# Down projection's seven-product units: one weight sum moved to an accumulating DMA, with the unit's piece order and the row-form schedule changed to match

A Trainium2 kernel in raw Bass, reviewed for correctness before it was run.

## The reference

~~~python
import jax, jax.numpy as jnp
from jax import lax
import numpy as np
D_MODEL = 2048
BATCH = 1
SEQ = 256
DEPTH = 1
N_ATTN_HEADS = 8
HEAD_DIM = 128
ATTN_WIDTH = N_ATTN_HEADS * HEAD_DIM
POOL_WIDTH = D_MODEL - ATTN_WIDTH
POOL_WINDOWS = (2, 4, 8, 16)
N_POOL_GROUPS = len(POOL_WINDOWS)
POOL_GROUP_DIM = POOL_WIDTH // N_POOL_GROUPS
MIX_WIDTH = ATTN_WIDTH + POOL_WIDTH
IN_PROJ_WIDTH = 3 * ATTN_WIDTH + POOL_WIDTH
MOBA_BLOCK = 256
MOBA_TOPK = 3
Q_CHUNK = 32
ROT_DIM = HEAD_DIM // 4
ROPE_THETA = 500000.0
D_FF = 5632
EPS = 1e-6
NEG_INF = -1e30
MAX_POS_OFFSET = 1024
kernel_name = "hymba_moba_pool_macaron_layer"
def rmsnorm(x, gain):
    xf = x.astype(jnp.float32)
    inv = lax.rsqrt(jnp.mean(xf * xf, axis=-1, keepdims=True) + EPS)
    return (xf * inv * gain.astype(jnp.float32)).astype(x.dtype)
def swiglu(h, w_gate, w_up, w_down):
    return (jax.nn.silu(h @ w_gate) * (h @ w_up)) @ w_down
def partial_rope(x, positions):
    inv_freq = ROPE_THETA ** (-jnp.arange(0, ROT_DIM, 2, dtype=jnp.float32) / ROT_DIM)
    ang = positions.astype(jnp.float32)[:, None, :, None] * inv_freq
    cos, sin = jnp.cos(ang), jnp.sin(ang)
    xr = x[..., :ROT_DIM].astype(jnp.float32)
    x1, x2 = xr[..., :ROT_DIM // 2], xr[..., ROT_DIM // 2:]
    rot = jnp.concatenate([x1 * cos - x2 * sin, x2 * cos + x1 * sin], axis=-1).astype(x.dtype)
    return jnp.concatenate([rot, x[..., ROT_DIM:]], axis=-1)
def moba_attention(q, k, v):
    B, H, S, Dh = q.shape
    nb = -(-S // MOBA_BLOCK)
    s_pad = nb * MOBA_BLOCK
    pad = ((0, 0), (0, 0), (0, s_pad - S), (0, 0))
    kb = jnp.pad(k, pad).reshape(B, H, nb, MOBA_BLOCK, Dh)
    vb = jnp.pad(v, pad).reshape(B, H, nb, MOBA_BLOCK, Dh)
    k_mean = jnp.mean(kb.astype(jnp.float32), axis=3)
    topk = min(MOBA_TOPK, nb)
    scale = HEAD_DIM ** -0.5
    n_chunks = S // Q_CHUNK
    q_chunks = q.reshape(B, H, n_chunks, Q_CHUNK, Dh).transpose(2, 0, 1, 3, 4)
    b_idx = jnp.arange(B)[:, None, None, None]
    h_idx = jnp.arange(H)[None, :, None, None]
    block_ids = jnp.arange(nb)
    def chunk_attn(args):
        c, qc = args
        q_start = c * Q_CHUNK
        qblk = q_start // MOBA_BLOCK
        gate = jnp.einsum('bhqd,bhnd->bhqn', qc.astype(jnp.float32), k_mean)
        gate = jnp.where(block_ids < qblk, gate, NEG_INF)
        _, sel = lax.top_k(gate, topk)
        sel_valid = sel < qblk
        k_sel = kb[b_idx, h_idx, sel]
        v_sel = vb[b_idx, h_idx, sel]
        s_sel = jnp.einsum('bhqd,bhqjpd->bhqjp', qc, k_sel).astype(jnp.float32) * scale
        s_sel = jnp.where(sel_valid[..., None], s_sel, NEG_INF).reshape(B, H, Q_CHUNK, topk * MOBA_BLOCK)
        k_own = lax.dynamic_index_in_dim(kb, qblk, axis=2, keepdims=False)
        v_own = lax.dynamic_index_in_dim(vb, qblk, axis=2, keepdims=False)
        s_own = jnp.einsum('bhqd,bhpd->bhqp', qc, k_own).astype(jnp.float32) * scale
        q_pos = q_start + jnp.arange(Q_CHUNK)
        k_pos = qblk * MOBA_BLOCK + jnp.arange(MOBA_BLOCK)
        s_own = jnp.where(k_pos[None, :] <= q_pos[:, None], s_own, NEG_INF)
        p = jax.nn.softmax(jnp.concatenate([s_sel, s_own], axis=-1), axis=-1)
        p_sel = p[..., :topk * MOBA_BLOCK].reshape(B, H, Q_CHUNK, topk, MOBA_BLOCK).astype(v.dtype)
        p_own = p[..., topk * MOBA_BLOCK:].astype(v.dtype)
        return (jnp.einsum('bhqjp,bhqjpd->bhqd', p_sel, v_sel)
                + jnp.einsum('bhqp,bhpd->bhqd', p_own, v_own))
    out = lax.map(chunk_attn, (jnp.arange(n_chunks), q_chunks))
    return out.transpose(1, 2, 0, 3, 4).reshape(B, H, S, Dh)
def multiscale_pool(u, pool_w, pool_scale):
    B, S, _ = u.shape
    ug = u.reshape(B, S, N_POOL_GROUPS, POOL_GROUP_DIM).astype(jnp.float32)
    csum = jnp.pad(jnp.cumsum(ug, axis=1), ((0, 0), (1, 0), (0, 0), (0, 0)))
    t = jnp.arange(S)
    windows = jnp.array(POOL_WINDOWS, dtype=jnp.int32)
    start = jnp.maximum(t[:, None] + 1 - windows[None, :], 0)
    count = (t[:, None] + 1 - start).astype(jnp.float32)
    g_idx = jnp.arange(N_POOL_GROUPS)[None, :]
    window_sum = csum[:, 1:] - csum[:, start, g_idx]
    pooled = (window_sum / count[None, :, :, None] - ug).astype(u.dtype)
    y = jnp.einsum('bsgc,gcd->bsgd', pooled, pool_w).reshape(B, S, POOL_WIDTH)
    return y * pool_scale
def setup_inputs(seed: int = 0) -> dict:
    key = jax.random.key(seed)
    ks = jax.random.split(key, 20)
    f32 = jnp.float32
    def normal(k, shape, fan_in):
        return jax.random.normal(k, shape, f32) * (fan_in ** -0.5)
    def gain(k, shape):
        return 1.0 + 0.02 * jax.random.normal(k, shape, f32)
    x = jax.random.normal(ks[0], (BATCH, SEQ, D_MODEL), f32)
    offsets = jax.random.randint(ks[1], (BATCH, 1), 0, MAX_POS_OFFSET, dtype=jnp.int32)
    positions = (jnp.arange(SEQ, dtype=jnp.int32)[None, :] + offsets).astype(jnp.int32)
    return {
        "x": x,
        "positions": positions,
        "norm_ffn1": gain(ks[2], (DEPTH, D_MODEL)),
        "w1_gate": normal(ks[3], (DEPTH, D_MODEL, D_FF), D_MODEL),
        "w1_up": normal(ks[4], (DEPTH, D_MODEL, D_FF), D_MODEL),
        "w1_down": normal(ks[5], (DEPTH, D_FF, D_MODEL), D_FF),
        "norm_mix": gain(ks[6], (DEPTH, D_MODEL)),
        "w_in": normal(ks[7], (DEPTH, D_MODEL, IN_PROJ_WIDTH), D_MODEL),
        "pool_w": normal(ks[8], (DEPTH, N_POOL_GROUPS, POOL_GROUP_DIM, POOL_GROUP_DIM), POOL_GROUP_DIM),
        "pool_scale": 1.0 + 0.1 * jax.random.normal(ks[9], (DEPTH, POOL_WIDTH), f32),
        "w_out": normal(ks[10], (DEPTH, MIX_WIDTH, D_MODEL), MIX_WIDTH),
        "norm_ffn2": gain(ks[11], (DEPTH, D_MODEL)),
        "w2_gate": normal(ks[12], (DEPTH, D_MODEL, D_FF), D_MODEL),
        "w2_up": normal(ks[13], (DEPTH, D_MODEL, D_FF), D_MODEL),
        "w2_down": normal(ks[14], (DEPTH, D_FF, D_MODEL), D_FF),
        "norm_final": gain(ks[15], (D_MODEL,)),
    }
def reference(x, positions, norm_ffn1, w1_gate, w1_up, w1_down, norm_mix, w_in, pool_w,
              pool_scale, w_out, norm_ffn2, w2_gate, w2_up, w2_down, norm_final):
    B, S, _ = x.shape
    for l in range(DEPTH):
        x = x + 0.5 * swiglu(rmsnorm(x, norm_ffn1[l]), w1_gate[l], w1_up[l], w1_down[l])
        h = rmsnorm(x, norm_mix[l])
        proj = h @ w_in[l]
        q, k, v, u = jnp.split(proj, [ATTN_WIDTH, 2 * ATTN_WIDTH, 3 * ATTN_WIDTH], axis=-1)
        to_heads = lambda t: t.reshape(B, S, N_ATTN_HEADS, HEAD_DIM).transpose(0, 2, 1, 3)
        q = partial_rope(to_heads(q), positions)
        k = partial_rope(to_heads(k), positions)
        attn = moba_attention(q, k, to_heads(v))
        attn = attn.transpose(0, 2, 1, 3).reshape(B, S, ATTN_WIDTH)
        pooled = multiscale_pool(u, pool_w[l], pool_scale[l])
        x = x + jnp.concatenate([attn, pooled], axis=-1) @ w_out[l]
        x = x + 0.5 * swiglu(rmsnorm(x, norm_ffn2[l]), w2_gate[l], w2_up[l], w2_down[l])
    return rmsnorm(x, norm_final)
_drawn_inputs = setup_inputs
def setup_inputs(seed=0):
    import zlib
    import numpy as np
    out = dict(_drawn_inputs(seed))
    spreads = {}
    factors = {'norm_ffn1': 6.471, 'norm_mix': 5.027, 'norm_ffn2': 8.0, 'norm_final': 2.747}
    for name, (base, spread) in spreads.items():
        noise = np.random.default_rng([zlib.crc32(name.encode()), seed]).standard_normal(out[name].shape)
        drawn = base * np.exp(spread * noise) if base else spread * noise
        out[name] = __import__('jax').numpy.asarray(drawn.astype(out[name].dtype))
    for name, factor in factors.items():
        out[name] = (out[name] * factor).astype(out[name].dtype)
    return out
~~~

## The kernel before

This version passed the check below.

Parts that the change does not touch are left out, as marked.

~~~python
from contextlib import ExitStack
import numpy as np
import concourse.bass as bass
from concourse import mybir
F32 = mybir.dt.float32
F32R = mybir.dt.float32r
I32 = mybir.dt.int32
ALU = mybir.AluOpType
ACT = mybir.ActivationFunctionType
AX_X = mybir.AxisListType.X
P = 128
D = 2048
S = 256
FF = 5632
HEADS = 8
HD = 128
AW = HEADS * HD
WINDOWS = (2, 4, 8, 16)
GROUPS = len(WINDOWS)
ROT = HD // 4
THETA = 500000.0
EPS = 1e-6
MASKED = -1e30
SCALE = HD ** -0.5
KT = D // P
FT = FF // P
SB = 4
QCOLS = SB * P
GATE_SBS = FF // QCOLS
PIECE_K = 2
SB_PIECES = KT // PIECE_K
BY_TILE = 2
TURNED_BY_PE = 6
GATE, UP = 0, 1
FIRST_ORDER = tuple((part, n) for n in range(TURNED_BY_PE) for part in (GATE, UP)) \
    + tuple((part, n) for part in (GATE, UP) for n in range(TURNED_BY_PE, SB_PIECES))
FIRST_GATE_END = 2 * TURNED_BY_PE + 2
FIRST_TURN_AT, FIRST_SQUARES = 6, 3
GROUP_COLS = 2 * P
RAW_SLOTS = 4
SPLIT_SLOTS = 4
TURN = 2 * RAW_SLOTS
PIECE = PIECE_K * QCOLS
ROW_BLOCKS = D // QCOLS
BLOCK_PIECES = FT // PIECE_K
ROW_PIECES = ROW_BLOCKS * BLOCK_PIECES
GATE_TURNS = 2 * GATE_SBS * SB_PIECES // TURN
FFN_TURNS = GATE_TURNS + ROW_PIECES // TURN
MID_TURNS = 12
MID_TURN = FFN_TURNS
MID_PIECES = MID_TURNS * TURN
FAST_SBS = GATE_SBS - 1
PAIRS = 3
ORDER = ("F0", "G8", "G10", "G12", "G14", "F1", "B0", "G6", "B1", "F3", "U6", "T1", "B21", "F2", "T2",
         "T4", "U8", "T3", "U10", "U12", "B22", "U14")
FAST_PIECES = len(ORDER)
GATE_PIECES = (GATE_SBS - FAST_SBS) * 2 * SB_PIECES + FAST_SBS * FAST_PIECES
UNITS, SECOND_UNITS = 8, 6
BESIDE_UNIT = (1, 1, 2, 1, 1, 1, 1, 2)
PAIR_ROWS = tuple((0, kc) for kc in range(8, 11)) + tuple((1, kc) for kc in range(4, 11))
UNIT_CHUNK = tuple(4 + i + sum(BESIDE_UNIT[:i]) for i in range(UNITS))
PAIR_CHUNKS = tuple((0, kc) for kc in range(4, 8)) \
    + tuple(chunk for i, n in enumerate(BESIDE_UNIT)
            for chunk in (("unit", i), *PAIR_ROWS[sum(BESIDE_UNIT[:i]):sum(BESIDE_UNIT[:i + 1])]))
ROW_CHUNKS = tuple((nb, kc) for nb in (2, 3) for kc in range(FT // 4))
SECOND_CHUNKS = tuple((2, kc) for kc in range(3, 7)) \
    + tuple(chunk for i in range(SECOND_UNITS)
            for chunk in (("second", i), (2, i + 7) if i < 4 else (3, i - 1))) \
    + tuple((3, kc) for kc in range(5, FT // 4))
def halves_of(chunks):
    return tuple((c, half) for c in chunks for half in range(2))
UNIT_PARTS = ((0, "F0"), (1, 0), (0, "F1"), (0, "F2"), (1, 1), (0, "F3"))
PAIR_PARTS = halves_of(range(4)) \
    + tuple((c + dc, part) for c, n in zip(UNIT_CHUNK, BESIDE_UNIT)
            for dc, part in UNIT_PARTS + ((2, 0), (2, 1)) * (n - 1))
ROW_PARTS = halves_of(range(22, 44))
SECOND_PARTS = halves_of(range(22, 26)) \
    + tuple((c + dc, part) for c in range(26, 26 + 2 * SECOND_UNITS, 2) for dc, part in UNIT_PARTS) \
    + halves_of(range(26 + 2 * SECOND_UNITS, 44))
DOWN_CHUNKS = (PAIR_CHUNKS + ROW_CHUNKS, PAIR_CHUNKS + SECOND_CHUNKS)
DOWN_PIECES = (PAIR_PARTS + ROW_PARTS, PAIR_PARTS + SECOND_PARTS)
DOWN_COUNT = tuple(len(pieces) for pieces in DOWN_PIECES)
DOWN_LAST = tuple(tuple(max(p for p, piece in enumerate(pieces) if piece[0] == c)
                        for c in range(44)) for pieces in DOWN_PIECES)
PAIR_PIECES = len(PAIR_PARTS)
SECOND_LAST = PAIR_PIECES + 8 + 6 * SECOND_UNITS
ROW_FORMS_AT = (5, 16, 30, 42)
ROW_LAST_H_AT = 18
ROW_P1_AT = (PAIR_PIECES - 2, SECOND_LAST - 2)
FOLD_AT = (PAIR_PIECES + 4, SECOND_LAST + 4)
BLOCK_ADDS = ({0: PAIR_PIECES, 1: PAIR_PIECES + 3, 2: PAIR_PIECES + BLOCK_PIECES + 3},
              {0: PAIR_PIECES, 1: PAIR_PIECES + 3, 2: SECOND_LAST + 3})
BLOCK_ENDS = ((PAIR_PIECES - 2, PAIR_PIECES, PAIR_PIECES + BLOCK_PIECES),
              (PAIR_PIECES - 2, PAIR_PIECES, SECOND_LAST))
BLOCK_TURNS_AT = (PAIR_PIECES + 8, PAIR_PIECES + 18, PAIR_PIECES + BLOCK_PIECES + 6)
BLOCK_FEEDS = (PAIR_PIECES + 17, PAIR_PIECES + BLOCK_PIECES + 5, PAIR_PIECES + BLOCK_PIECES + 15)
BLOCK_SQUARES = ((PAIR_PIECES + 9, PAIR_PIECES + 13, PAIR_PIECES + BLOCK_PIECES + 7),
                 (PAIR_PIECES + 9, PAIR_PIECES + 13, SECOND_LAST + 9))
BLOCK_GAINS = (SECOND_LAST + 8, SECOND_LAST + 9, SECOND_LAST + 10)
MID_FIRST = GATE_PIECES + DOWN_COUNT[0]
CHUNK_OF = {"F0": ("g1", 0), "F2": ("u1", 1), "F3": ("g1", 0), "G6": ("g1", 2), "U6": ("u1", 2),
# ... lines 102 to 105 left out
NARROW = ("F2", "B0", "B1")
SLOT_OF = {"g1": 0, "u2": 0, "u1": 1, "u3": 1, "g2": 2, "g0": 2, "g3": 3, "u0": 3}
SECOND = ("g0", "u0", "u2", "u3")
LOADS = (("g1", -6), ("g2", -2), ("u1", -1), ("g3", 0), ("g0", 3), ("u0", 5), ("u2", 10), ("u3", 14))
SUMS = ("t1_far", "t3_far", "t2_far", "t4_far", "t1", "t2", "t4")
SPLIT_BEFORE = {"t1_far": "F0", "t2_far": "F1", "t1": "B1", "t2": "T1", "t4": "B21"}
SUM_FOR = {"F1": "t3_far", "F3": "t4_far", "T1": "t1", "T2": "t2", "T4": "t4"}
# ... lines 113 to 117 left out
ROW_COLS = (0, 2 * AW, AW, QCOLS, AW + QCOLS, 2 * AW + QCOLS)
ROW_BANKS = (4, 6, 0, 2, 6, 0)
ROW_ORDER = tuple((b, kc) for kcs in ((0, 1, 2), (3,)) for b in (Q0, V0) for kc in kcs) \
    + tuple((b, kc) for b in (K0, Q1, K1, V1) for kc in range(4))
ROW_ENDS = (14, 16, 24, 32, 40, 48)
QK_BLOCKS, V_BLOCKS = (Q0, K0, Q1, K1), (V0, V1)
U_PIECES = 4
U_GROUPS = (3, 2, 1, 0)
U_BANKS = (6, 0, 6, 0)
U_READ_AT = tuple(U0 + U_PIECES * (j + 1) + 3 for j in range(GROUPS))
NEAR_AT = {65: 1, 67: 0}
ROTATE_AT = (18, 28, 36, 44)
ROW_AT = 40
W_BANKS = (4, 6, 4, 6)
W0_ORDER = (0, 1, 3, 2)
HEAD_STEP = 3
SCORES_AT, TURN_AT, VALUES_AT = 36, 39, 42
KEYS = ((0, P), (P, 3 * P))
MIX_AT, MIXED_AT = 67, 71
MIX_GROUPS, MIX_BANKS = (2, 3, 0, 1), (6, 0, 0, 2)
MIX_WEIGHTS_AT = (60, 61)
POOLED_AT = {67: (3, 2), 69: (1, 0)}
GATE_BANK, UP_BANK = 0, 2
BY_BLOCK = tuple((part, kc) for blocks in ((0, 1, 2), (3,)) for part in ("gate", "up")
                 for kc in blocks)
DOWN_BANKS = (0, 2, 0, 2)
SQUARE_AT, ADD_AT = 7, 3
TURN_H_AT, TURN_STEPS, SILU_AT = 4, 8, 12
EXCHANGED = 16 * 16
RESTORE_AT, RESTORES = 22, 4
FORMS_AT = 13
LAST_TURN_AT, LAST_FEED_AT = 4, 12
SQ = 32
TAIL_PIECES = 4
STORED = ((0, S, 1, 0), (QCOLS, 2 * QCOLS, 0, 1), (S, QCOLS, 2, 0), (3 * QCOLS, D, 3, 0),
          (2 * QCOLS, 3 * QCOLS, 0, 2))
SCALED_BY_ACT = (slice(QCOLS, 2 * QCOLS), slice(2 * QCOLS, 3 * QCOLS))
SCALED_BY_DVE = (slice(0, S), slice(S, QCOLS), slice(3 * QCOLS, D))
LAST_HALVES = (slice(3 * QCOLS, 3 * QCOLS + S), slice(3 * QCOLS + S, D))
ROOT_D = float(np.sqrt(D))
EARLY_MEAN_AT = SECOND_LAST + 11
TWO_PI = 2 * np.pi
PI_A = 6.28125
PI_B = float(np.float32(np.round((TWO_PI - PI_A) * 2.0 ** 20) / 2.0 ** 20))
PI_C = float(np.float32(TWO_PI - PI_A - PI_B))
ROUND_MAGIC = 1.5 * 2.0 ** 23
PI_32 = float(np.nextafter(np.float32(np.pi), np.float32(0)))
def layer_kernel(nc, x, positions, norm_ffn1, w1_gate, w1_up, w1_down, norm_mix, w_in, pool_w,
                 pool_scale, w_out, norm_ffn2, w2_gate, w2_up, w2_down, norm_final,
                 c_ident, c_mask, c_ratio, c_freq, out):
    with ExitStack() as ctx:
# ... lines 169 to 241 left out
        x_saved = nc.dram_tensor("x_saved", (S, D), F32, kind="Internal").ap()
        banks = ctx.enter_context(nc.psum_tensor("banks", [P, 8, 512], F32))
        def sem(name):
            return ctx.enter_context(nc.semaphore(name))
# ... lines 246 to 272 left out
        whole_act_ready = sem("whole_act_ready")
        form_step = sem("form_step")
        raw_forms_ready = sem("raw_forms_ready")
        forms_hi_ready = sem("forms_hi_ready")
        forms_ready = sem("forms_ready")
        p1_copied = sem("p1_copied")
        row_whole_ready = sem("row_whole_ready")
        row_form_step = sem("row_form_step")
        raw_row_forms_ready = sem("raw_row_forms_ready")
        row_forms_hi_ready = sem("row_forms_hi_ready")
        row_forms_ready = sem("row_forms_ready")
        row_summed = sem("row_summed")
        row_p1_copied = sem("row_p1_copied")
        row_folded = sem("row_folded")
        fold_step = sem("fold_step")
        merged = sem("merged")
        folded = sem("folded")
        h_turned = sem("h_turned")
        h_hi_ready = sem("h_hi_ready")
        h_ready = sem("h_ready")
        block_added = sem("block_added")
        block_squared = sem("block_squared")
        block_gained = sem("block_gained")
        sums_added = sem("sums_added")
        sum_begun = sem("sum_begun")
# ... lines 298 to 352 left out
        W_ADDED = 2 * ROW_BLOCKS
# ... lines 354 to 367 left out
        def fast_split(part, p, shift):
# ... lines 369 to 371 left out
            return part[:, slot, 0:width_of(ORDER[p])]
        def net(f):
            return f["sb"] // GATE_SBS
        def down_raw(f, p):
# ... lines 376 to 388 left out
        def row_forms_of(stage):
            return row_forms[:, (stage + 1) % 4, :, :, :, :]
        def is_unit(nb):
            return nb in ("unit", "second")
        def unit_count(f, nb, i):
            return UNITS * (net(f) + (nb == "second")) + i
        def folds_before(f, second):
# ... lines 396 to 400 left out
        def _(sp):
            def load(dst, src, first, c, wait=True):
                if wait:
                    sp.wait_ge(lo_ready, first + 2 * c - 2 * RAW_SLOTS + 2)
                sp.dma_start(dst, src).then_inc(raw_landed[c % RAW_SLOTS], 16)
            def load_wide(w, kc, col, first, c, wait=True):
                load(raw[:, c % RAW_SLOTS, :].rearrange("p (t n) -> p t n", n=QCOLS),
                     w[kc * 4 * P:(kc + 1) * 4 * P, bass.ds(col, QCOLS)]
# ... lines 409 to 414 left out
            def load_fast(f, i, shift):
                first = fast_first(f, i)
                for chunk, free in LOADS:
# ... lines 418 to 420 left out
                    sp.dma_start(raw[:, slot, :].rearrange("p (t n) -> p t n", n=QCOLS),
                                 f[part][kc * 4 * P:(kc + 1) * 4 * P, QCOLS:]
                                 [:, bass.ds((i - 1) * QCOLS, QCOLS)]
                                 .rearrange("(t p) n -> p t n", p=P)).then_inc(raw_landed[slot], 16)
            def load_gate_up_by_block(f):
                for c, (part, kc) in enumerate(BY_BLOCK):
                    load_wide(f[part], kc, 0, f["first"], c)
            def load_start():
# ... lines 429 to 432 left out
                def half_chunk(p):
# ... lines 434 to 436 left out
                    sp.dma_start(raw[:, p // 2 % RAW_SLOTS, p % 2 * PIECE:(p % 2 + 1) * PIECE]
                                 .rearrange("p (t n) -> p t n", n=QCOLS),
                                 (w1_gate, w1_up)[part][2 * n * P:2 * (n + 1) * P, 0:QCOLS]
                                 .rearrange("(t p) n -> p t n", p=P))\
                      .then_inc((half_landed, raw_landed)[p % 2][p // 2 % RAW_SLOTS], 16)
                sp.dma_start(ident[:, :], c_ident).then_inc(first_const_landed, 16)
                x_pair(0)
# ... lines 444 to 521 left out
        def _(pe):
# ... lines 523 to 704 left out
                return rows_of(t, p % SPLIT_SLOTS, DOWN_BANKS[nb], h, (k, k + 1), begin,
                               FT if pair and nb % 2 == 0 else FT - 1)
            def down(f):
                first, sb, count = f["first"] + GATE_PIECES, f["sb"] + GATE_SBS, DOWN_COUNT[net(f)]
                chunks, pieces, begun = DOWN_CHUNKS[net(f)], DOWN_PIECES[net(f)], set()
                pe.wait_ge(silu_ready, sb)
                for p, (c, part) in enumerate(pieces):
                    nb, kc = chunks[c]
                    if nb == 0:
                        pe.wait_ge(h_ready, f["sb"] + kc + 1)
                    if nb == "unit" and kc == 0 and part == "F2":
                        pe.wait_ge(product_ready, sb)
                    if nb == "unit" and part == "F1":
                        pe.wait_ge(row_forms_ready, len(ROW_FORMS_AT) * net(f) + kc // 2 + 1)
                    if nb == "second" and kc == 0 and part == "F0":
                        pe.wait_ge(row_folded, 8 * (folds_before(f, 0) + 1))
                        pe.wait_ge(block_added, f["added"] + 4)
                    if nb in (2, 3) and nb not in begun:
                        begun.add(nb)
                        pe.wait_ge(block_added, f["added"] + 2 * (nb - 1))
                    pe.wait_ge(lo_ready, first + p + 1)
                    if is_unit(nb):
                        unit_piece(part, kc, p % SPLIT_SLOTS,
                                   UNITS if nb == "unit" else SECOND_UNITS).then_inc(piece_used, 1)
                    elif f["turn"] == 0 or p < count - TAIL_PIECES:
                        for t in range(2):
# ... lines 731 to 864 left out
        def _(act_e):
            def round_piece(turn, first, p, fresh=False):
                s = p % SPLIT_SLOTS
                if fresh:
                    act_e.wait_ge((half_landed, raw_landed)[p % 2][p // 2 % RAW_SLOTS],
                                  (p // TURN + 1) * 16)
                elif p % 2 == 0:
                    act_e.wait_ge(raw_landed[(p // 2) % RAW_SLOTS], (turn + p // TURN + 1) * 16)
                if not (fresh and p < SPLIT_SLOTS):
                    act_e.wait_ge(piece_used, first + p - SPLIT_SLOTS + 1)
# ... lines 875 to 877 left out
            def round_tile(p, k):
                if p == 0:
                    act_e.wait_ge((first_tile_landed, half_landed[0])[k], 16)
                else:
                    act_e.wait_ge(raw_landed[0], 16)
                off = p * PIECE + k * QCOLS
                act_e.activation(w_hi[:, p, k * QCOLS:(k + 1) * QCOLS], raw[:, 0, off:off + QCOLS],
# ... lines 885 to 970 left out
            def round_fast(turn, first, nth, p, shift):
                name = ORDER[p]
                act_e.wait_ge(piece_used, first + p - SPLIT_SLOTS + 1)
                if name in SUM_FOR:
                    act_e.wait_ge(summed, len(SUMS) * nth + SUMS.index(SUM_FOR[name]) + 1)
                elif name == "T3":
                    act_e.wait_ge(t3_landed, 16 * (nth + 1))
                else:
                    chunk = CHUNK_OF[name][0]
                    act_e.wait_ge(raw_landed[raw_slot(chunk, shift)],
                                  (turn + (2 if chunk in SECOND else 1)) * 16)
                act_e.activation(fast_split(w_hi, p, shift), fast_raw(name, shift),
                                 ACT.Copy).then_inc(hi_ready, 1)
            def copy_p1(first, fi):
                act_e.wait_ge(piece_used, first + ORDER.index("B1") + 1)
                act_e.wait_ge(product_ready, fi)
                act_e.activation(folds[:, 1, :], banks[:, P1_BANK, :],
# ... lines 988 to 997 left out
                for p, name in enumerate(ORDER):
                    round_fast(turn, first, nth, p, shift)
                    if name == COPY_P1_AT:
                        copy_p1(first, fi)
                    if name == ROUND_FAST_AT:
                        round_h(fi - 1, SB * i - SB, turned)
                silu_fast(merges_of(f, i))
            def round_down(turn, f, first, p):
                c, part = DOWN_PIECES[net(f)][p]
                act_e.wait_ge(raw_landed[c % RAW_SLOTS], (turn + c // RAW_SLOTS + 1) * 16)
                act_e.wait_ge(piece_used, first + p - SPLIT_SLOTS + 1)
                if part in ("F1", "F3"):
                    act_e.wait_ge(row_summed, 4 * unit_count(f, *DOWN_CHUNKS[net(f)][c])
                                  + (2 if part == "F1" else 4))
                act_e.activation(down_split(w_hi, f, p), down_raw(f, p),
                                 ACT.Copy).then_inc(hi_ready, 1)
            def round_row_forms(f, n):
                act_e.wait_ge(raw_row_forms_ready, len(ROW_FORMS_AT) * net(f) + n + 1)
                act_e.activation(row_forms_of(n)[:, 0, :, :, :], raw_row_forms[:, :, :, :],
                                 ACT.Copy).then_inc(row_forms_hi_ready, 1)
            def copy_row_p1(f, first, second):
                last = (UNIT_CHUNK[-1], 24 + 2 * SECOND_UNITS)[second]
                act_e.wait_ge(piece_used, first + DOWN_PIECES[net(f)].index((last, "F0")) + 1)
                if second:
                    act_e.wait_ge(block_squared, 2 * ROW_BLOCKS * 3 + 4)
                else:
                    act_e.wait_ge(raw_row_forms_ready, len(ROW_FORMS_AT) * (net(f) + 1))
                act_e.activation(gu[:, 0, :], banks[:, P1_BANK, :],
                                 ACT.Copy).then_inc(row_p1_copied, 1)
            def down(f):
                turn, first = f["turn"] + GATE_TURNS, f["first"] + GATE_PIECES
                sb = f["sb"] + GATE_SBS
                for p in range(DOWN_COUNT[net(f)]):
                    round_down(turn, f, first, p)
                    if p - 2 in ROW_FORMS_AT:
                        round_row_forms(f, ROW_FORMS_AT.index(p - 2))
                    if p == ROW_LAST_H_AT:
                        round_h(sb - 1, FT - SB, last_turned)
                    if p == ROW_P1_AT[0]:
                        copy_row_p1(f, first, 0)
                    if f["turn"] and p == ROW_P1_AT[1]:
                        copy_row_p1(f, first, 1)
                    if f["turn"] and p == 19:
                        act_e.wait_ge(ones_ready, 1)
                        act_e.activation(col_tmp[:, 1, :], ones[:, 0:2],
                                         ACT.Sqrt).then_inc(sqrt_loaded, 1)
                    if f["turn"] == 0 and p in BLOCK_FEEDS:
                        act_e.wait_ge(gains_ready, 2)
                        feed_block(1, BLOCK_FEEDS.index(p))
                    if p in BLOCK_SQUARES[net(f)]:
                        nb = BLOCK_SQUARES[net(f)].index(p)
                        act_e.wait_ge(block_added, f["added"] + 2 * nb + 2)
                        act_e.wait_ge(row_folded, 8 * (folds_before(f, nb == 2 and net(f)) + 1))
                        square_block(f["norm"] + 1, nb)
            def last_rows(t):
# ... lines 1053 to 1177 left out
        def _(dve):
            def split_piece(first, p):
# ... lines 1180 to 1182 left out
                dve.tensor_tensor(w_lo[:, s, :], raw[:, (p // 2) % RAW_SLOTS, off:off + PIECE],
                                  w_hi[:, s, :].bitcast(F32), ALU.subtract).then_inc(lo_ready, 1)
            def split_tile(p, k):
                dve.wait_ge((tile_hi_ready, hi_ready)[k], p + 1)
# ... lines 1187 to 1327 left out
            def split_forms(f):
# ... lines 1329 to 1331 left out
                dve.tensor_tensor(forms[:, 1, :, :, :], raw_forms[:, :, :, :],
                                  forms[:, 0, :, :, :].bitcast(F32),
                                  ALU.subtract).then_inc(forms_ready, 1)
                dve.wait_ge(forms_ready, n)
                dve.memset(folds[:, :, :], 0.0).then_inc(folded, 1)
            def add_sum(name, first, nth, turn, shift):
                done = len(SUMS) * nth
                if name in SPLIT_BEFORE:
                    dve.wait_ge(lo_ready, first + ORDER.index(SPLIT_BEFORE[name]) + 1)
                g0, u0, g1, u1 = (raw[:, raw_slot(c, shift), :] for c in ("g0", "u0", "g1", "u1"))
                tile = lambda chunk, j: chunk[:, j * QCOLS:(j + 1) * QCOLS]
                low, high = slice(0, PIECE), slice(PIECE, 2 * PIECE)
                if name == "t1_far":
                    for c in ("g1", "u1"):
                        dve.wait_ge(raw_landed[raw_slot(c, shift)], (turn + 1) * 16)
                    dst, src = tile(g1, 0), tile(u1, 0)
                elif name == "t3_far":
                    dve.wait_ge(summed, done + 1)
                    dst, src = tile(u1, 0), tile(u1, 1)
                elif name == "t2_far":
                    dve.wait_ge(summed, done + 1)
                    dst, src = tile(g1, 0), tile(u1, 1)
                elif name == "t4_far":
                    dve.wait_ge(summed, done + 3)
                    dst, src = tile(g1, 1), tile(g1, 0)
                elif name == "t1":
                    for c in ("g0", "u0"):
                        dve.wait_ge(raw_landed[raw_slot(c, shift)], (turn + 2) * 16)
                    dst, src = g0[:, low], u0[:, low]
                elif name == "t2":
                    dve.wait_ge(summed, done + 5)
                    dst, src = g0[:, low], u0[:, high]
                else:
                    dve.wait_ge(summed, done + 6)
                    dst, src = g0[:, high], g0[:, low]
                dve.tensor_tensor(dst, dst, src, ALU.add).then_inc(summed, 1)
            def split_fast(first, p, shift):
                dve.wait_ge(hi_ready, first + p + 1)
                dve.tensor_tensor(fast_split(w_lo, p, shift), fast_raw(ORDER[p], shift),
                                  fast_split(w_hi, p, shift).bitcast(F32),
                                  ALU.subtract).then_inc(lo_ready, 1)
            def merge(first, merges):
                dve.wait_ge(piece_used, first)
# ... lines 1375 to 1384 left out
            def fold_c11(first, nth):
                dve.wait_ge(piece_used, first + ORDER.index("B21") + 1)
                dve.wait_ge(p1_copied, nth + 1)
                dve.tensor_tensor(gu[:, 0, :], banks[:, GATE_BANK, :], folds[:, 1, :],
                                  ALU.add).then_inc(fold_step, 1)
            def fold_v(first, nth):
                dve.wait_ge(piece_used, first + ORDER.index("T2") + 1)
                dve.tensor_tensor(gu[:, 1, :], banks[:, R6_BANK, :], folds[:, 1, :],
                                  ALU.subtract).then_inc(fold_step, 1)
            def fold_v_n5(nth):
                dve.wait_ge(fold_step, 4 * nth + 2)
                dve.tensor_tensor(folds[:, 0, :], banks[:, N5_BANK, :], gu[:, 1, :],
                                  ALU.add).then_inc(fold_step, 1)
            def fold_v_n7(first, nth):
                dve.wait_ge(piece_used, first + ORDER.index("T3") + 1)
                dve.wait_ge(fold_step, 4 * nth + 3)
                dve.tensor_tensor(gu[:, 1, :], banks[:, N7_BANK, :], gu[:, 1, :],
# ... lines 1402 to 1442 left out
            def split_down(f, first, p):
                dve.wait_ge(hi_ready, first + p + 1)
                dve.tensor_tensor(down_split(w_lo, f, p), down_raw(f, p),
                                  down_split(w_hi, f, p).bitcast(F32),
                                  ALU.subtract).then_inc(lo_ready, 1)
            row_form_steps = [0]
            def make_row_forms(f, n):
# ... lines 1450 to 1455 left out
                dve.wait_ge(h_ready, f["sb"] + n + 1)
                dve.wait_ge(row_forms_ready, done)
                if n == 0:
                    dve.wait_ge(h_squared, f["sb"] + GATE_SBS)
                    dve.wait_ge(piece_used, f["first"] + GATE_PIECES)
                whole = gu[:, :, :].rearrange("p a (b n) -> p (a b) n", n=S)
                dve.tensor_tensor(whole, h[:, tiles, 0:S].bitcast(F32),
                                  h[:, tiles, S:2 * S].bitcast(F32),
                                  ALU.add).then_inc(row_whole_ready, 1)
                dve.wait_ge(row_whole_ready, done + 1)
                pairs = gu[:, :, :].rearrange("p i (k t n) -> p i k t n", k=2, t=2)
                a11, a21 = (pairs[:, :, 0, t, :] for t in range(2))
# ... lines 1468 to 1470 left out
                stepped(dve.tensor_tensor(s2, a11, s5, ALU.subtract))
                stepped(dve.tensor_tensor(s7, a21, a11, ALU.subtract))
                dve.tensor_tensor(s12, a12, s2, ALU.subtract).then_inc(raw_row_forms_ready, 1)
            def split_row_forms(f, n):
                done = len(ROW_FORMS_AT) * net(f) + n
                dve.wait_ge(row_forms_hi_ready, done + 1)
                dve.wait_ge(raw_row_forms_ready, done + 1)
                dve.tensor_tensor(row_forms_of(n)[:, 1, :, :, :], raw_row_forms[:, :, :, :],
                                  row_forms_of(n)[:, 0, :, :, :].bitcast(F32),
                                  ALU.subtract).then_inc(row_forms_ready, 1)
            def add_row_sums(f, first, p):
                c, part = DOWN_PIECES[net(f)][p]
                done = 4 * unit_count(f, *DOWN_CHUNKS[net(f)][c])
                w11, w12, w21, w22 = (raw[:, c % RAW_SLOTS, n * QCOLS:(n + 1) * QCOLS]
                                      for n in range(4))
                dve.wait_ge(lo_ready, first + p + 1)
                if part == "F0":
                    dve.tensor_tensor(w11, w11, w12, ALU.add).then_inc(row_summed, 1)
                    dve.wait_ge(row_summed, done + 1)
                    dve.tensor_tensor(w12, w12, w22, ALU.add).then_inc(row_summed, 1)
                else:
                    dve.wait_ge(row_summed, done + 2)
                    dve.tensor_tensor(w11, w11, w22, ALU.add).then_inc(row_summed, 1)
                    dve.wait_ge(row_summed, done + 3)
                    dve.tensor_tensor(w21, w21, w11, ALU.add).then_inc(row_summed, 1)
            def fold_rows(f, n, second):
                done = 8 * folds_before(f, second) + 2 * n
                rows = [[xr[:, t, nb * QCOLS:(nb + 1) * QCOLS]
                         for nb in (2 * second, 2 * second + 1)] for t in range(2)]
                low, high = gu[:, 0, :], gu[:, 1, :]
                def add_half(row, part, weight):
                    return dve.scalar_tensor_tensor(row, part, weight, row, ALU.mult, ALU.add)
                dve.wait_ge(block_added, f["added"] + 4 + 2 * second)
                dve.wait_ge(row_folded, done)
                if n == 0:
                    dve.wait_ge(row_p1_copied, folds_before(f, second) + 1)
                    add_half(rows[0][0], low, 0.5).then_inc(row_folded, 1)
                    dve.wait_ge(row_folded, done + 1)
                    dve.tensor_tensor(low, banks[:, R6_BANK, :], low,
                                      ALU.subtract).then_inc(row_folded, 1)
                elif n == 1:
                    dve.tensor_tensor(high, banks[:, N5_BANK, :], low,
                                      ALU.add).then_inc(row_folded, 1)
                    dve.wait_ge(row_folded, done + 1)
                    dve.tensor_tensor(low, banks[:, N7_BANK, :], low,
                                      ALU.add).then_inc(row_folded, 1)
# ... lines 1517 to 1519 left out
                else:
                    dve.tensor_tensor(high, banks[:, N7_BANK, :], high,
                                      ALU.add).then_inc(row_folded, 1)
                    dve.wait_ge(row_folded, done + 1)
                    add_half(rows[1][1], high, 0.5).then_inc(row_folded, 1)
            def down(f):
                first, sb = f["first"] + GATE_PIECES, f["sb"] + GATE_SBS
                for p, (c, part) in enumerate(DOWN_PIECES[net(f)]):
                    split_down(f, first, p)
                    if p == ADD_AT:
                        merge(first, merges_of(f, GATE_SBS))
                        merged_product(sb - 1, merges_of(f, GATE_SBS))
                    if p == TURN_H_AT:
                        square_h(sb - 1)
                    if part in ("F0", "F1"):
                        add_row_sums(f, first, p)
                    if p in ROW_FORMS_AT:
                        make_row_forms(f, ROW_FORMS_AT.index(p))
                    if p - 3 in ROW_FORMS_AT:
                        split_row_forms(f, ROW_FORMS_AT.index(p - 3))
                    if p == ROW_LAST_H_AT + 1:
                        split_h(sb - 1, FT - SB, last_turned)
                    for nb, at_piece in BLOCK_ADDS[net(f)].items():
                        if p == at_piece:
                            dve.wait_ge(x_restored, (net(f) + 1) * 16 * RESTORES)
                            add_block(nb, DOWN_BANKS[nb], 0.5, first + BLOCK_ENDS[net(f)][nb])
                    for second in range(1 + net(f)):
                        if 0 <= p - FOLD_AT[second] < 4:
                            fold_rows(f, p - FOLD_AT[second], second)
                    if f["turn"] == 0:
                        for b, begin in enumerate(BLOCK_TURNS_AT):
                            if 0 <= p - begin < TURN_STEPS:
# ... lines 1552 to 1660 left out
            def near_window(g):
                def step(ins):
                    near_steps[0] += 1
                    ins.then_inc(window_step, 1)
                    dve.wait_ge(window_step, near_steps[0])
                dve.wait_ge(u_ready, U_GROUPS.index(g) + 1)
                dve.wait_ge(pooled_hi_groups, 2)
                own = u[:, 2 * g:2 * g + 2, :]
# ... lines 1669 to 1679 left out
                dve.scalar_tensor_tensor(own, cur, 1.0 / WINDOWS[g], own, ALU.mult,
                                         ALU.subtract).then_inc(pooled_lo_groups, 1)
            def middle():
                for p in range(MID_PIECES):
# ... lines 1684 to 1750 left out
                    if (p - VALUES_AT - 5) % HEAD_STEP == 0 and 0 <= hd < HEADS:
                        dve.wait_ge(attn_hi_ready, hd + 1)
                        dve.tensor_tensor(h[:, hd, S:2 * S], banks[:, 3, 0:S],
                                          h[:, hd, 0:S].bitcast(F32),
                                          ALU.subtract).then_inc(attn_ready, 1)
                    if p in MIX_WEIGHTS_AT:
                        n = MIX_WEIGHTS_AT.index(p)
                        gs = slice(2 * n, 2 * n + 2)
                        dve.wait_ge(mix_hi_ready, n + 1)
                        dve.tensor_tensor(mix_lo[:, gs, :, :], pool_w_sb[:, gs, :, :],
                                          mix_hi[:, gs, :, :].bitcast(F32),
                                          ALU.subtract).then_inc(mix_lo_ready, 1)
                    if p in POOLED_AT:
                        for j, g in enumerate(POOLED_AT[p]):
                            dve.wait_ge(pooled_hi_ready, (1 if g >= 2 else 3) + j)
                            dve.tensor_tensor(pooled[:, 2 * g:2 * g + 2, S:2 * S],
                                              u[:, 2 * g:2 * g + 2, :],
                                              pooled[:, 2 * g:2 * g + 2, 0:S].bitcast(F32),
                                              ALU.subtract).then_inc(pooled_lo_ready, 1)
                    if p == MIXED_AT:
                        for j, g in enumerate(MIX_GROUPS):
                            for db in range(2):
                                k = 2 * g + db
                                dve.wait_ge(pool_mix_hi, 2 * j + db + 1)
                                dve.scalar_tensor_tensor(
                                    h[:, HEADS + k, S:2 * S], mixed_sums(g, db),
                                    gains[:, 3 * KT + k:3 * KT + k + 1],
                                    h[:, HEADS + k, 0:S].bitcast(F32), ALU.mult,
                                    ALU.subtract).then_inc(pool_mix_ready, 1)
                    if p >= W0 + 8:
                        nb = (p - W0) // 8
# ... lines 1782 to 1804 left out
        def _(pool):
            def far_windows():
                n = [0]
                def step(ins):
                    n[0] += 1
                    ins.then_inc(pool_step, 1)
                    pool.wait_ge(pool_step, n[0])
                for g in (3, 2):
                    pool.wait_ge(u_ready, U_GROUPS.index(g) + 1)
                    own = u[:, 2 * g:2 * g + 2, :]
                    cur = own
# ... lines 1816 to 1825 left out
                    step(pool.tensor_scalar(cur, cur, 1.0 / WINDOWS[g], None, ALU.mult))
                    pool.tensor_tensor(own, cur, own, ALU.subtract).then_inc(pooled_hi_groups, 1)
            def exchange(n, dst):
                pool.wait_ge(h_squared, n + 1)
                for q in range(SB):
                    for c in range(SB):
# ... lines 1832 to 1835 left out
            for f in ffns:
                if f["turn"]:
                    pool.wait_ge(block_added, f["added"])
                    pool.dma_start(x_saved.rearrange("(t p) n -> p t n", p=P),
                                   xr[:, :, :]).then_inc(x_stored, 16)
                for i in range(1, GATE_SBS):
                    exchange(f["sb"] + i - 1, turned)
                    slot = raw_slot("u0", 0 if i % 2 else 2)
                    pool.wait_ge(summed, len(SUMS) * (f["fast"] + i - 1) + SUMS.index("t1") + 1)
                    pool.dma_start(raw[:, slot, 0:PIECE].rearrange("p (t n) -> p t n", n=QCOLS),
                                   f["up"][2 * P:4 * P, i * QCOLS:(i + 1) * QCOLS]
                                   .rearrange("(t p) n -> p t n", p=P),
                                   accum_op=ALU.add).then_inc(t3_landed, 16)
                exchange(f["sb"] + GATE_SBS - 1, last_turned)
                if f["turn"] == 0:
                    pool.wait_ge(qk_ready, 4)
                    far_windows()
TRIG_STEPS = 11
QK_TILES = (0, HEADS, SB, HEADS + SB)
_INS = ["x", "positions", "norm_ffn1", "w1_gate", "w1_up", "w1_down", "norm_mix", "w_in", "pool_w",
        "pool_scale", "w_out", "norm_ffn2", "w2_gate", "w2_up", "w2_down", "norm_final"]
_DROP_LEAD = {"x", "w1_gate", "w1_up", "w1_down", "w_in", "pool_w", "w_out", "w2_gate", "w2_up",
              "w2_down"}
def shape_constants():
    q = np.arange(P)[:, None]
    k = np.arange(S)[None, :]
    mask = np.concatenate([np.where(k <= q + t * P, 0.0, MASKED) for t in range(2)], axis=1)
# ... lines 1863 to 1875 left out
def kernel(**inputs):
# ... lines 1877 to 1883 left out
    for name, a in named.items():
        arrays[f"in_{name}"] = a
        ap = nc.dram_tensor(f"in_{name}", a.shape, _mybir.dt.from_np(a.dtype),
                            kind="ExternalInput").ap()
        args[name] = ap[0] if name in _DROP_LEAD else ap
    o = nc.dram_tensor("out_0", (1, S, D), _mybir.dt.float32, kind="ExternalOutput").ap()
# ... lines 1890 to 1894 left out
~~~

## The change

In each seven-product unit of the down projection, the sum w12 + w22 is now formed by a GpSimd DMA that adds w22's rows from DRAM onto w12 in the raw slot. DVE then makes three sums per unit instead of four: w11 + w12 (already w11 + w12 + w22), w21 + w11, and finally w11 - w22 to recover w11 + w12. To suit this, the parts run in the order F0, F3, F2, F1. The row forms are made, rounded and split at pieces that finish them just before F3.

~~~diff
--- before.py
+++ after.py
@@ -68,9 +68,9 @@
             for chunk in (("second", i), (2, i + 7) if i < 4 else (3, i - 1))) \
     + tuple((3, kc) for kc in range(5, FT // 4))
 def halves_of(chunks):
     return tuple((c, half) for c in chunks for half in range(2))
-UNIT_PARTS = ((0, "F0"), (1, 0), (0, "F1"), (0, "F2"), (1, 1), (0, "F3"))
+UNIT_PARTS = ((0, "F0"), (1, 0), (0, "F3"), (0, "F2"), (1, 1), (0, "F1"))
 PAIR_PARTS = halves_of(range(4)) \
     + tuple((c + dc, part) for c, n in zip(UNIT_CHUNK, BESIDE_UNIT)
             for dc, part in UNIT_PARTS + ((2, 0), (2, 1)) * (n - 1))
 ROW_PARTS = halves_of(range(22, 44))
@@ -83,9 +83,9 @@
 DOWN_LAST = tuple(tuple(max(p for p, piece in enumerate(pieces) if piece[0] == c)
                         for c in range(44)) for pieces in DOWN_PIECES)
 PAIR_PIECES = len(PAIR_PARTS)
 SECOND_LAST = PAIR_PIECES + 8 + 6 * SECOND_UNITS
-ROW_FORMS_AT = (5, 16, 30, 42)
+ROW_FORMS_AT = (4, 16, 30, 42)
 ROW_LAST_H_AT = 18
 ROW_P1_AT = (PAIR_PIECES - 2, SECOND_LAST - 2)
 FOLD_AT = (PAIR_PIECES + 4, SECOND_LAST + 4)
 BLOCK_ADDS = ({0: PAIR_PIECES, 1: PAIR_PIECES + 3, 2: PAIR_PIECES + BLOCK_PIECES + 3},
@@ -281,8 +281,9 @@
         raw_row_forms_ready = sem("raw_row_forms_ready")
         row_forms_hi_ready = sem("row_forms_hi_ready")
         row_forms_ready = sem("row_forms_ready")
         row_summed = sem("row_summed")
+        row_t3_landed = sem("row_t3_landed")
         row_p1_copied = sem("row_p1_copied")
         row_folded = sem("row_folded")
         fold_step = sem("fold_step")
         merged = sem("merged")
@@ -713,9 +714,9 @@
                     if nb == 0:
                         pe.wait_ge(h_ready, f["sb"] + kc + 1)
                     if nb == "unit" and kc == 0 and part == "F2":
                         pe.wait_ge(product_ready, sb)
-                    if nb == "unit" and part == "F1":
+                    if nb == "unit" and part == "F3":
                         pe.wait_ge(row_forms_ready, len(ROW_FORMS_AT) * net(f) + kc // 2 + 1)
                     if nb == "second" and kc == 0 and part == "F0":
                         pe.wait_ge(row_folded, 8 * (folds_before(f, 0) + 1))
                         pe.wait_ge(block_added, f["added"] + 4)
@@ -1006,10 +1007,10 @@
                 c, part = DOWN_PIECES[net(f)][p]
                 act_e.wait_ge(raw_landed[c % RAW_SLOTS], (turn + c // RAW_SLOTS + 1) * 16)
                 act_e.wait_ge(piece_used, first + p - SPLIT_SLOTS + 1)
                 if part in ("F1", "F3"):
-                    act_e.wait_ge(row_summed, 4 * unit_count(f, *DOWN_CHUNKS[net(f)][c])
-                                  + (2 if part == "F1" else 4))
+                    act_e.wait_ge(row_summed, 3 * unit_count(f, *DOWN_CHUNKS[net(f)][c])
+                                  + (3 if part == "F1" else 2))
                 act_e.activation(down_split(w_hi, f, p), down_raw(f, p),
                                  ACT.Copy).then_inc(hi_ready, 1)
             def round_row_forms(f, n):
                 act_e.wait_ge(raw_row_forms_ready, len(ROW_FORMS_AT) * net(f) + n + 1)
@@ -1028,10 +1029,10 @@
                 turn, first = f["turn"] + GATE_TURNS, f["first"] + GATE_PIECES
                 sb = f["sb"] + GATE_SBS
                 for p in range(DOWN_COUNT[net(f)]):
                     round_down(turn, f, first, p)
-                    if p - 2 in ROW_FORMS_AT:
-                        round_row_forms(f, ROW_FORMS_AT.index(p - 2))
+                    if p - 4 in ROW_FORMS_AT:
+                        round_row_forms(f, ROW_FORMS_AT.index(p - 4))
                     if p == ROW_LAST_H_AT:
                         round_h(sb - 1, FT - SB, last_turned)
                     if p == ROW_P1_AT[0]:
                         copy_row_p1(f, first, 0)
@@ -1479,21 +1480,21 @@
                                   row_forms_of(n)[:, 0, :, :, :].bitcast(F32),
                                   ALU.subtract).then_inc(row_forms_ready, 1)
             def add_row_sums(f, first, p):
                 c, part = DOWN_PIECES[net(f)][p]
-                done = 4 * unit_count(f, *DOWN_CHUNKS[net(f)][c])
+                unit = unit_count(f, *DOWN_CHUNKS[net(f)][c])
+                done = 3 * unit
                 w11, w12, w21, w22 = (raw[:, c % RAW_SLOTS, n * QCOLS:(n + 1) * QCOLS]
                                       for n in range(4))
                 dve.wait_ge(lo_ready, first + p + 1)
                 if part == "F0":
+                    dve.wait_ge(row_t3_landed, 16 * (unit + 1))
                     dve.tensor_tensor(w11, w11, w12, ALU.add).then_inc(row_summed, 1)
                     dve.wait_ge(row_summed, done + 1)
-                    dve.tensor_tensor(w12, w12, w22, ALU.add).then_inc(row_summed, 1)
+                    dve.tensor_tensor(w21, w21, w11, ALU.add).then_inc(row_summed, 1)
                 else:
                     dve.wait_ge(row_summed, done + 2)
-                    dve.tensor_tensor(w11, w11, w22, ALU.add).then_inc(row_summed, 1)
-                    dve.wait_ge(row_summed, done + 3)
-                    dve.tensor_tensor(w21, w21, w11, ALU.add).then_inc(row_summed, 1)
+                    dve.tensor_tensor(w11, w11, w22, ALU.subtract).then_inc(row_summed, 1)
             def fold_rows(f, n, second):
                 done = 8 * folds_before(f, second) + 2 * n
                 rows = [[xr[:, t, nb * QCOLS:(nb + 1) * QCOLS]
                          for nb in (2 * second, 2 * second + 1)] for t in range(2)]
@@ -1530,14 +1531,14 @@
                         merge(first, merges_of(f, GATE_SBS))
                         merged_product(sb - 1, merges_of(f, GATE_SBS))
                     if p == TURN_H_AT:
                         square_h(sb - 1)
-                    if part in ("F0", "F1"):
+                    if part in ("F0", "F3"):
                         add_row_sums(f, first, p)
                     if p in ROW_FORMS_AT:
                         make_row_forms(f, ROW_FORMS_AT.index(p))
-                    if p - 3 in ROW_FORMS_AT:
-                        split_row_forms(f, ROW_FORMS_AT.index(p - 3))
+                    if p - 5 in ROW_FORMS_AT:
+                        split_row_forms(f, ROW_FORMS_AT.index(p - 5))
                     if p == ROW_LAST_H_AT + 1:
                         split_h(sb - 1, FT - SB, last_turned)
                     for nb, at_piece in BLOCK_ADDS[net(f)].items():
                         if p == at_piece:
@@ -1846,8 +1847,16 @@
                                    f["up"][2 * P:4 * P, i * QCOLS:(i + 1) * QCOLS]
                                    .rearrange("(t p) n -> p t n", p=P),
                                    accum_op=ALU.add).then_inc(t3_landed, 16)
                 exchange(f["sb"] + GATE_SBS - 1, last_turned)
+                for c, (nb, kc) in enumerate(DOWN_CHUNKS[net(f)]):
+                    if is_unit(nb):
+                        col = QCOLS if nb == "unit" else 3 * QCOLS
+                        pool.wait_ge(raw_landed[c % RAW_SLOTS],
+                                     (f["turn"] + GATE_TURNS + c // RAW_SLOTS + 1) * 16)
+                        pool.dma_start(raw[:, c % RAW_SLOTS, QCOLS:2 * QCOLS],
+                                       f["down"][(2 * kc + 1) * P:(2 * kc + 2) * P, col:col + QCOLS],
+                                       accum_op=ALU.add).then_inc(row_t3_landed, 16)
                 if f["turn"] == 0:
                     pool.wait_ge(qk_ready, 4)
                     far_windows()
 TRIG_STEPS = 11
~~~

## The check

The check is the build for the chip, then a run in the instruction-level simulator with its race detector on. The run must end, and the outputs must be finite and agree with the reference within bounds. The ways it can end:

A. it passes
B. a data race: two accesses to the same memory (SBUF, PSUM or DRAM) that nothing orders, a PSUM bank conflict among them
C. a semaphore race: a wait that different increments can meet, or an increment or clear that is not ordered with a wait and can change what the wait sees
D. deadlock or hang: instructions wait on each other for ever, whether the build finds the cycle, the simulator stops, or the run times out
E. NaN or inf turns up in an output or on the way
F. wrong values: finite, but they differ from the reference by more than the check allows
G. a read of memory that was never written or still holds another tile's data, or an access out of bounds
H. the build refuses the kernel: no space, an operand or instruction that the hardware rules do not allow, or a check of the builder such as low-precision accumulation
I. the chip stops the program with an error

## The review, before the run

**Sums and layout.** The gate path's tile names suggest that F0 and F3 read w11 and w21, F1 reads w11 and w12, and F2 reads w22 alone. `down_raw` itself is not shown. Raw w12 is then never a product operand, so adding onto it early is legal.
- After F0, w11 holds w11+w12+w22 and w21 holds w21 plus that sum. These are the operands F3 had before.
- After F3, `ALU.subtract` gives w11+w12, and w12 already holds w12+w22, as F1 needs. The extra rounding is negligible.
- The DMA source is row tile `2 * kc + 1`, column block 1 for "unit" and 3 for "second". That is w22.

**row_summed.** There are now three increments per unit. F3 waits for 3u+2 and F1 for 3u+3. The F3 branch waits for done+2. Each wait has its increment, and all come from DVE in order.

**raw slots.** Pool waits on `raw_landed[c % RAW_SLOTS]` with the value ACT uses. The slot is reloaded only after F1's split, which follows DVE's wait on the DMA. The DMA's write to tile 1 runs beside F0's reads of tiles 0 and 2, which are disjoint if `down_raw` is strided as inferred.

**Row forms.** Stages are made at 4, 16, 30, 42, rounded on ACT at 8, 20, 34, 46, and split at 9, 21, 35, 47. PE needs them at F3, pieces 10, 22, 36, 48. At piece 4, `square_h(sb - 1)` precedes `make_row_forms` in DVE order, so the `h_squared` wait is met.

**PSUM.** F3 now writes its banks before F2's `product_ready` wait. The `row_forms_ready` wait on F3 already follows DVE's merge, product and squaring. F0 and F2 keep their places. The last F1 of the eight "unit" chunks ends at piece 57, before `fold_rows` can start.

**Deadlock.** Pool reaches the new loop after the last `exchange`, which needs `h_squared` from piece 4. DVE first blocks on Pool at piece 8. Chunk 4 is loaded after piece 1. No cycle is visible.

**row_t3_landed deserves the least trust.** It is one semaphore for all units. DVE waits `dve.wait_ge(row_t3_landed, 16 * (unit + 1))`. Pool issues each DMA after only that chunk's `raw_landed`. Nothing makes Pool wait for the previous accumulate or for DVE's use of it.

Working the pieces through, with reload times inferred from `DOWN_LAST`:
- Unit 0 is chunk 4 and its F0 is piece 8. Unit 1 is chunk 6, whose load needs chunk 2's last piece, 5. Unit 1's DMA can therefore be issued before DVE reaches the wait for 16.
- Unit 2 is chunk 8, released by chunk 4's last piece, 13. Unit 1's wait is at piece 14.
- Unit 3 is chunk 11. Its load follows chunk 10's, which needs piece 19. Unit 2's wait is at piece 20.

So two DMAs that increment the same semaphore can be in flight, and no chain runs from the first landing to the second issue. The wait for 16 can be met by part of unit 0's increments and part of unit 1's. DVE would then read a w12 that is not complete.

The Trainium skill's page "DMA: Bandwidth & Descriptors" describes this case. Sixteen engines finish independently, a shared count can fill from the later DMA, and the advice is one semaphore per in-flight slot. Being on one Pool queue does not order completions.

The older code avoids this. `raw_landed` is per slot and `half_landed` splits the two halves of a slot. The gate's `t3_landed` DMA is gated by that block's own `summed` t1 count. The new loop has no such gate. A semaphore per raw slot, or a Pool wait on the previous landing, would close the gap.

What remains open is whether the race detector treats DMAs of one queue as completing in order. If it does, the version passes.

Chances: A 0.23, B 0.09, C 0.58, D 0.03, E 0.01, F 0.03, G 0.01, H 0.01, I 0.01.

Forecast: C

## The result

The version failed with a semaphore race.

~~~text
SemaphoreRace: DVE (I-8712) waits for semaphore $152 row_t3_landed >= 16, which can be met by Pool (I-11040) (incremented it to 16) and also by Pool (I-11042) (incremented it to 32): on hardware the wait may pass after either.
~~~

## The repair

A later version passed the same check. Against the failing version:

~~~diff
--- before.py
+++ after.py
@@ -276,19 +276,19 @@
         forms_hi_ready = sem("forms_hi_ready")
         forms_ready = sem("forms_ready")
         p1_copied = sem("p1_copied")
         row_whole_ready = sem("row_whole_ready")
         row_form_step = sem("row_form_step")
         raw_row_forms_ready = sem("raw_row_forms_ready")
         row_forms_hi_ready = sem("row_forms_hi_ready")
         row_forms_ready = sem("row_forms_ready")
         row_summed = sem("row_summed")
-        row_t3_landed = sem("row_t3_landed")
+        row_t3_landed = [sem(f"row_t3_landed{j}") for j in range(2)]
         row_p1_copied = sem("row_p1_copied")
         row_folded = sem("row_folded")
         fold_step = sem("fold_step")
         merged = sem("merged")
         folded = sem("folded")
         h_turned = sem("h_turned")
         h_hi_ready = sem("h_hi_ready")
         h_ready = sem("h_ready")
         block_added = sem("block_added")
@@ -1481,19 +1481,19 @@
                                   ALU.subtract).then_inc(row_forms_ready, 1)
             def add_row_sums(f, first, p):
                 c, part = DOWN_PIECES[net(f)][p]
                 unit = unit_count(f, *DOWN_CHUNKS[net(f)][c])
                 done = 3 * unit
                 w11, w12, w21, w22 = (raw[:, c % RAW_SLOTS, n * QCOLS:(n + 1) * QCOLS]
                                       for n in range(4))
                 dve.wait_ge(lo_ready, first + p + 1)
                 if part == "F0":
-                    dve.wait_ge(row_t3_landed, 16 * (unit + 1))
+                    dve.wait_ge(row_t3_landed[unit % 2], 16 * (unit // 2 + 1))
                     dve.tensor_tensor(w11, w11, w12, ALU.add).then_inc(row_summed, 1)
                     dve.wait_ge(row_summed, done + 1)
                     dve.tensor_tensor(w21, w21, w11, ALU.add).then_inc(row_summed, 1)
                 else:
                     dve.wait_ge(row_summed, done + 2)
                     dve.tensor_tensor(w11, w11, w22, ALU.subtract).then_inc(row_summed, 1)
             def fold_rows(f, n, second):
                 done = 8 * folds_before(f, second) + 2 * n
                 rows = [[xr[:, t, nb * QCOLS:(nb + 1) * QCOLS]
@@ -1849,19 +1849,20 @@
                                    accum_op=ALU.add).then_inc(t3_landed, 16)
                 exchange(f["sb"] + GATE_SBS - 1, last_turned)
                 for c, (nb, kc) in enumerate(DOWN_CHUNKS[net(f)]):
                     if is_unit(nb):
                         col = QCOLS if nb == "unit" else 3 * QCOLS
                         pool.wait_ge(raw_landed[c % RAW_SLOTS],
                                      (f["turn"] + GATE_TURNS + c // RAW_SLOTS + 1) * 16)
                         pool.dma_start(raw[:, c % RAW_SLOTS, QCOLS:2 * QCOLS],
                                        f["down"][(2 * kc + 1) * P:(2 * kc + 2) * P, col:col + QCOLS],
-                                       accum_op=ALU.add).then_inc(row_t3_landed, 16)
+                                       accum_op=ALU.add)\
+                            .then_inc(row_t3_landed[unit_count(f, nb, kc) % 2], 16)
                 if f["turn"] == 0:
                     pool.wait_ge(qk_ready, 4)
                     far_windows()
 TRIG_STEPS = 11
 QK_TILES = (0, HEADS, SB, HEADS + SB)
 _INS = ["x", "positions", "norm_ffn1", "w1_gate", "w1_up", "w1_down", "norm_mix", "w_in", "pool_w",
         "pool_scale", "w_out", "norm_ffn2", "w2_gate", "w2_up", "w2_down", "norm_final"]
 _DROP_LEAD = {"x", "w1_gate", "w1_up", "w1_down", "w_in", "pool_w", "w_out", "w2_gate", "w2_up",
               "w2_down"}
~~~

## Why

**The fault.** The change forms w12 + w22 with one Pool DMA per unit. Every such DMA ends in `accum_op=ALU.add).then_inc(row_t3_landed, 16)`, on one semaphore for all units. DVE waits for a given unit with `dve.wait_ge(row_t3_landed, 16 * (unit + 1))`. That wait means "this unit's data is in" only if the next unit's DMA cannot add to the count before this unit's has landed. No printed line ensures this.

**What Pool waits for.** Before each DMA, Pool waits only on `raw_landed[c % RAW_SLOTS]` for its own chunk. It does not wait for the previous DMA to land, nor for anything DVE does after that landing.

**The count.** The first two units are chunks 4 and 6, in slots 0 and 2.
- Pieces 0 to 7 are the halves of chunks 0 to 3, so unit 0's "F0" is piece 8. DVE's wait for 16 follows that piece's split.
- Chunk 6 takes over chunk 2's slot, whose last piece is 5. Its load can therefore land before DVE reaches the wait at piece 8.
- Pool enters the loop after its last `exchange`, which waits on `h_squared`. DVE calls `square_h` at piece 4 (`TURN_H_AT`).

Pool can thus issue the DMAs for units 0 and 1 one after the other. Only this loop increments `row_t3_landed`, so the increments to 16 and 32 in the message belong to units 0 and 1. The message says that the wait for 16 can be met by either. The slot-reuse condition is inferred from `DOWN_LAST`; the SP code that loads the down projection is not printed.

**The repair.** All three hunks act together.
- The semaphore becomes a list of two.
- Pool increments `row_t3_landed[unit_count(f, nb, kc) % 2]`.
- DVE waits with `dve.wait_ge(row_t3_landed[unit % 2], 16 * (unit // 2 + 1))`.

`unit_count` runs 0 to 7, then 8 to 15, then 16 to 21. Unit u is therefore the (u // 2 + 1)th increment of its parity, and the counts match.

Two semaphores suffice because units u and u + 2 are already ordered.
- Unit 2 is chunk 8, which reuses slot 0 after chunk 4's last piece, 13. DVE splits piece 13 after its wait at piece 8. Unit 2's load, and so its DMA, comes after unit 0's wait.
- Unit 3 is chunk 11, which follows chunk 7's last piece, 18. Unit 1's wait is at piece 14.
- Unit 4 is chunk 13, which follows chunk 9's last piece, 24. Unit 2's wait is at piece 20.
- Units 5 to 7 are chunks 15, 17 and 19, and reuse the slots of units 3 to 5 (chunks 11, 13 and 15) after their last pieces. Units 10 to 15 repeat the pattern in the second net, and units 8 and 9 come a whole net after units 6 and 7.
- Units 16 and 17 are chunks 26 and 28, which follow chunks 22 and 24. Those begin at piece 60, after the waits of units 14 and 15 at pieces 46 and 52.
- The "second" units are two chunks apart, so among them u + 2 reuses u's own slot.

At most one DMA per semaphore can be outstanding while its wait is pending. This cures the fault and does not merely hide it: each wait now has one DMA that can meet it.

**What is unrelated.** The repair leaves the part order, `ROW_FORMS_AT`, the offsets 4 and 5, the three-count `row_summed` and the subtract as they were, and it passed. None of them caused the failure.

**What is not settled.** The message covers only the pair 16 and 32. By the piece count, units 1 and 2 had the same gap: chunk 8 is released at piece 13 and unit 1's wait is at piece 14. A single semaphore with a Pool wait on the previous landing would also order the DMAs (not run).

## On a chip

Yes, it could do harm: part of unit 1's increments could fill the count to 16 while some of unit 0's w22 had not yet been added, so DVE would add an incomplete w12 into w11 and w21, and wrong weights would follow with no error. This rests on the Trainium skill's page "DMA: Bandwidth & Descriptors", which says that each engine posts its own +1 and reports stale data on trn2 when two DMAs in flight shared a semaphore; this kernel was not run on a chip.

## The review in hindsight

The review named the semaphore and chose the right letter. The deciding step was to ask what gates the next increment: "Nothing makes Pool wait for the previous accumulate or for DVE's use of it." It then counted pieces: chunk 6 is released by piece 5 and the wait for 16 is at piece 8. The message names exactly those first two increments.

The remedy it offered first, "A semaphore per raw slot", is more than was needed. Its own piece counts already show that units 0 and 2 are ordered, since piece 13 comes after the wait at piece 8, and the repair used two semaphores.

It left open whether DMAs of one queue count as completing in order. The run settles that for this pair: the detector does not accept it.

## What to carry to other kernels

When a change adds a stream of DMAs that share one counting semaphore, find for each wait the earliest moment at which the next DMA can be issued. If that issue depends neither on the wait having passed nor on the earlier DMA's full count having arrived, the count is ambiguous, even when all the DMAs come from one queue. Count how many DMAs can be outstanding at once, give each its own semaphore, and check that a semaphore's next DMA is issued only after the wait on its last one; here two, chosen by parity, passed the check, and by the piece counts slot reuse already ordered units two apart.
